# A change to a kernel

A Trainium2 kernel in raw Bass. Each change is traced through the code before it is run; then its result is given, and at the end why.

## The inputs

From the reference program:

~~~python
D_MODEL = 2048
BATCH = 1
SEQ = 256
DEPTH = 2
DEC_BATCH = 8
DEC_SEQ = 4
PAST_LEN = 2048
PAGE_SIZE = 128
N_MIXERS = 2
N_A_LAYERS = (DEPTH + 1) // 2
N_B_LAYERS = DEPTH // 2
A_HEADS = 8
A_DK = D_MODEL // (2 * A_HEADS)
A_DV = D_MODEL // A_HEADS
A_CHUNK = 64
B_EXPAND = 2
B_DINNER = B_EXPAND * D_MODEL
B_HEADDIM = 64
B_HEADS = B_DINNER // B_HEADDIM
B_GROUPS = 8
B_DSTATE = 128
B_DCONV = 4
B_CONV_DIM = B_DINNER + 2 * B_GROUPS * B_DSTATE
B_CHUNK = 128
D_FF = 5632
FFN_CONV = 3
EPS = 1e-6
kernel_name = 'hybrid_mlstm_mamba2_convffn_step'
F32 = jnp.float32
_drawn_inputs = setup_inputs
def setup_inputs(seed: int = 0) -> dict:
    key = jax.random.key(seed)
    ks = iter(jax.random.split(key, 48))
    def nrm(shape, scale):
        return scale * jax.random.normal(next(ks), shape, F32)
    a_cols = 2 * A_HEADS * A_DK + 2 * A_HEADS * A_DV + 2 * A_HEADS
    b_cols = B_DINNER + B_CONV_DIM + B_HEADS
    i_bias = nrm((N_A_LAYERS, A_HEADS), 0.1)
    f_bias = jnp.linspace(3.0, 6.0, A_HEADS, dtype=F32)[None] + nrm((N_A_LAYERS, A_HEADS), 0.1)
    dt0 = jnp.exp(jax.random.uniform(next(ks), (N_B_LAYERS, B_HEADS), F32, math.log(1e-3), math.log(1e-1)))
    b_dt_bias = dt0 + jnp.log(-jnp.expm1(-dt0))
    b_A_log = jnp.log(jax.random.uniform(next(ks), (N_B_LAYERS, B_HEADS), F32, 1.0, 16.0))
    return {
        'x_prompt': nrm((BATCH, SEQ, D_MODEL), 1.0),
        'x_sample': nrm((DEC_BATCH, DEC_SEQ, D_MODEL), 1.0),
        'state_mlstm_C': nrm((N_A_LAYERS, DEC_BATCH, A_HEADS, A_DK, A_DV), 0.3),
        'state_mlstm_n': nrm((N_A_LAYERS, DEC_BATCH, A_HEADS, A_DK), 0.3),
        'state_mlstm_m': nrm((N_A_LAYERS, DEC_BATCH, A_HEADS), 1.0),
        'state_ssm': nrm((N_B_LAYERS, DEC_BATCH, B_HEADS, B_HEADDIM, B_DSTATE), 0.5),
        'state_ssm_conv': nrm((N_B_LAYERS, DEC_BATCH, B_DCONV - 1, B_CONV_DIM), 1.0),
        'state_ffn_conv': nrm((DEPTH, DEC_BATCH, FFN_CONV - 1, 2 * D_FF), 1.0),
        'norm_mix': 1.0 + nrm((DEPTH, D_MODEL), 0.05),
        'norm_ffn': 1.0 + nrm((DEPTH, D_MODEL), 0.05),
        'norm_final': 1.0 + nrm((D_MODEL,), 0.05),
        'a_w_in': nrm((N_A_LAYERS, D_MODEL, a_cols), D_MODEL ** -0.5),
        'a_b_if': jnp.concatenate([i_bias, f_bias], axis=-1),
        'a_w_out': nrm((N_A_LAYERS, A_HEADS * A_DV, D_MODEL), (A_HEADS * A_DV) ** -0.5),
        'b_w_in': nrm((N_B_LAYERS, D_MODEL, b_cols), D_MODEL ** -0.5),
        'b_conv_w': nrm((N_B_LAYERS, B_DCONV, B_CONV_DIM), B_DCONV ** -0.5),
        'b_conv_b': nrm((N_B_LAYERS, B_CONV_DIM), 0.02),
        'b_dt_bias': b_dt_bias,
        'b_A_log': b_A_log,
        'b_D': 1.0 + nrm((N_B_LAYERS, B_HEADS), 0.1),
        'b_norm_w': 1.0 + nrm((N_B_LAYERS, B_DINNER), 0.05),
        'b_w_out': nrm((N_B_LAYERS, B_DINNER, D_MODEL), B_DINNER ** -0.5),
        'f_w_up': nrm((DEPTH, D_MODEL, 2 * D_FF), D_MODEL ** -0.5),
        'f_conv_w': nrm((DEPTH, FFN_CONV, 2 * D_FF), FFN_CONV ** -0.5),
        'f_conv_b': nrm((DEPTH, 2 * D_FF), 0.02),
        'f_w_down': nrm((DEPTH, D_FF, D_MODEL), D_FF ** -0.5),
    }
def setup_inputs(seed=0):
    import zlib
    import numpy as np
    out = dict(_drawn_inputs(seed))
    spreads = {}
    factors = {'f_conv_b': 3.875}
    for name, (base, spread) in spreads.items():
        noise = np.random.default_rng([zlib.crc32(name.encode()), seed]).standard_normal(out[name].shape)
        drawn = base * np.exp(spread * noise) if base else spread * noise
        out[name] = __import__('jax').numpy.asarray(drawn.astype(out[name].dtype))
    for name, factor in factors.items():
        out[name] = (out[name] * factor).astype(out[name].dtype)
    return out
~~~

## The kernel

This version passes the check below. Parts that the changes do not touch are left out, as marked.

~~~python
from contextlib import ExitStack
import numpy as np
import concourse.bass as bass
from concourse import mybir
F32 = mybir.dt.float32
F32R = mybir.dt.float32r
ACT = mybir.ActivationFunctionType
ALU = mybir.AluOpType
P = 128
D_MODEL = 2048
KT = D_MODEL // P
TP, NB, SL = 256, 8, 4
TS = NB * SL
T = TP + TS
# ... lines 15 to 24 left out
SC = TP + P + TS
# ... lines 26 to 37 left out
N_FHALF = 2 * FH + KT
N_BIN = N_F0 + 2 * N_FHALF + 1
# ... lines 40 to 51 left out
class Count:
    def __init__(self, base, *terms):
        self.base, self.terms = base, terms
    def plus(self, n):
        return Count(self.base + n, *self.terms)
    def times(self, n):
        return Count(self.base * n, *[(r, s * n) for r, s in self.terms])
# ... lines 59 to 65 left out
    def value(self):
# ... lines 67 to 70 left out
def wait(eng, sem, count):
    if isinstance(count, int):
        count = Count(count)
    if count.base <= 0:
        return
    eng.wait_ge(sem, count.value)
class Own:
    def __init__(self, eng, sem):
        self.eng, self.sem, self.n = eng, sem, 0
    def mark(self, ins):
        ins.then_inc(self.sem, 1)
        self.n += 1
    def sync(self):
        wait(self.eng, self.sem, self.n)
    def link(self, ins):
        self.mark(ins)
        self.sync()
def trunk(nc, d, o):
    with ExitStack() as ctx:
        def sb(name, shape, dt=F32, stack=ctx):
            return stack.enter_context(nc.sbuf_tensor(name, shape, dt))
        def sem(name):
# ... lines 93 to 99 left out
        ident = sb("ident", [P, P])
        mean_mat = sb("mean_mat", [P, P])
        future = sb("future", [P, SC])
# ... lines 103 to 108 stand in the diff
        b_normw = sb("b_normw", [P, 32, 1])
        b_skip = sb("b_skip", [P, 32, 1])
        b_small = sb("b_small", [64, 2])
        rstd = sb("rstd", [P, T])
        sumsq = sb("sumsq", [P, T])
        work = sb("work", [P, 2, T])
        with ExitStack() as st:
            ones = sb("ones", [P, P], F32, st)
            seg_drop = sb("seg_drop", [8, T], F32, st)
# ... lines 118 to 150 left out
        with ExitStack() as st:
            b_out_hi = sb("b_out_hi", [P, KT, T], F32R, st)
            b_out_lo = sb("b_out_lo", [P, KT, T], F32R, st)
            b_io = sb("b_io", [P, 2, 10, T], F32, st)
            b_sT = sb("b_sT", [P, NB, P], F32, st)
            b_s = sb("b_s", [P, NB, P], F32, st)
            b_sp = sb("b_sp", [P, P], F32, st)
            b_old = sb("b_old", [P, 6, NB * 3], F32, st)
# ... lines 159 to 168 stand in the diff
            b_sel = sb("b_sel", [P, 2, P], F32R, st)
            b_cb = sb("b_cb", [P, SC], F32, st)
            b_dec = sb("b_dec", [P, 2, SC], F32, st)
            b_bt = sb("b_bt", [P, 3, P], F32, st)
            b_x3 = sb("b_x3", [3 * TS, P], F32R, st)
            b_b3 = sb("b_b3", [3 * TS, P], F32R, st)
# ... lines 175 to 183 stand in the diff
        raw_landed = [sem("raw_landed0"), sem("raw_landed1")]
        w_high, w_low, chunk_done, proj_taken, res_added = map(sem, (
            "w_high", "w_low", "chunk_done", "proj_taken", "res_added"))
        consts_in, norm_w_in, y_ready, y_stored = map(sem, (
            "consts_in", "norm_w_in", "y_ready", "y_stored"))
        x_in = [sem(f"x_in{n}") for n in range(4)]
        act_own, dve_own, pool_own, pool_passed, pe_passed = map(sem, (
            "act_own", "dve_own", "pool_own", "pool_passed", "pe_passed"))
        squared, sq_added, mean_ready, var_ready, root_ready = map(sem, (
            "squared", "sq_added", "mean_ready", "var_ready", "root_ready"))
        hn_hi_ready, hn_lo_ready, rstd_ready = map(sem, (
            "hn_hi_ready", "hn_lo_ready", "rstd_ready"))
        a_n_in, ga_exp, ga_onep, ga_ln, ga_logs, ga_rows, ga_turned, ga_done = map(sem, (
            "a_n_in", "ga_exp", "ga_onep", "ga_ln", "ga_logs", "ga_rows", "ga_turned", "ga_done"))
        a_sel_ready, a_scores, a_kv0, a_dlog, a_dexp, a_kv0_tok, a_probs, a_v1, a_v1_tok, a_vmask = map(sem, (
            "a_sel_ready", "a_scores", "a_kv0", "a_dlog", "a_dexp", "a_kv0_tok", "a_probs", "a_v1", "a_v1_tok",
            "a_vmask"))
        a_num, a_htmp, a_hhi, a_hlo, a_cupd, a_cadd, a_cp_ready = map(sem, (
            "a_num", "a_htmp", "a_hhi", "a_hlo", "a_cupd", "a_cadd", "a_cp_ready"))
        a_c_in, a_c_out = [sem("a_c_in0"), sem("a_c_in1")], [sem("a_c_out0"), sem("a_c_out1")]
        a_cp_out, a_nm_out, a_steps, a_otanh, a_klow = map(sem, (
            "a_cp_out", "a_nm_out", "a_steps", "a_otanh", "a_klow"))
        f_old_in, f_prefix, f_tap0, f_tap1, f_conved, f_gated, f_silu, f_prod, f_ahi, f_alo, f_kept, f_new_out = map(sem, (
            "f_old_in", "f_prefix", "f_tap0", "f_tap1", "f_conved", "f_gated", "f_silu", "f_prod", "f_ahi", "f_alo",
            "f_kept", "f_new_out"))
        gb_exp, gb_onep, gb_ln, gb_logs, gb_rows, gb_turned, gb_done, gb_high, gb_low = map(sem, (
            "gb_exp", "gb_onep", "gb_ln", "gb_logs", "gb_rows", "gb_turned", "gb_done", "gb_high", "gb_low"))
        b_old_in, b_prefix, b_tap0, b_taps, b_conved, b_tanh, b_silu, b_kept, b_new_out, b_ztanh, b_zready = map(sem, (
            "b_old_in", "b_prefix", "b_tap0", "b_taps", "b_conved", "b_tanh", "b_silu", "b_kept", "b_new_out",
            "b_ztanh", "b_zready"))
# ... lines 214 to 219 stand in the diff
        b_s_in, b_sT_in, b_s_out, b_sp_out, b_steps, b_xhigh, b_xlow, b_blow = map(sem, (
            "b_s_in", "b_sT_in", "b_s_out", "b_sp_out", "b_steps", "b_xhigh", "b_xlow", "b_blow"))
        def packed(ap):
            return ap[:, TP:T].rearrange("p (b l) -> p b l", l=SL)
        def f_samples(ap):
            return ap[:, TP + 2:FP].rearrange("p (b l) -> p b l", l=SL + 2)
# ... lines 226 to 232 stand in the diff
        block = ctx.enter_context(nc.Block())
        @block.sync
        def _(sp):
            def load(c, src, cols):
                wait(sp, w_low, c.plus(-1))
                sp.dma_start(w_raw[:, c.base % 2, 0:cols], src).then_inc(raw_landed[c.base % 2], 16)
# ... lines 239 to 283 left out
        def _(pe):
            def gemm(c, bank, hi, lo, tiles, first=True, last=True, each=None, at=0, done=True):
                wait(pe, w_low, c.plus(1))
                s, out = c.base % 2, ps[:, bank, 0:T]
                for k, t in enumerate(tiles):
                    if each is not None:
                        each(k)
                    col = slice((at + k) * P, (at + k + 1) * P)
# ... lines 292 to 297 left out
            def mm(out, lhs, rhs, start=True, stop=True):
                return nc.tensor.matmul(out, lhs, rhs, start=start, stop=stop, skip_group_check=True)
# ... lines 300 to 402 left out
            def ffn(layer, c0, n0, ea0, ed0, k):
                norm(k)
                with pe.Fori(0, 2) as h:
                    with pe.Fori(0, FH // 2) as i:
                        for j in range(4):
                            wait(pe, proj_taken, Count(ea0 + j - 3, (h, 2 * FH), (i, 4)))
# ... lines 409 to 426 left out
            def gate_columns_b():
                pe.wait_ge(gb_rows, 1)
                for n, row in enumerate((0, 1, 2)):
# ... lines 430 to 442 stand in the diff
                    turn_blocks(M1, bT)
                    for k in range(4):
                        turn(ps[:, M2, k * P:(k + 1) * P], b_io[:, p, 2 + k, 0:P])
                        m = turn(ps[:, M3, k * P:(k + 1) * P], b_io[:, p, 2 + k, P:TP])
                    m.then_inc(b_cbx, 1)
                if j in (1, 3, 5, 7):
                    k = (j - 1) // 2
                    if j == 1:
                        wait(pe, b_xt_out, u.plus(1))
                        for n in range(4):
                            m = turn(ps[0:TS, M2, n * P:(n + 1) * P], b_io[:, p, 2 + n, TP:T])
                        m.then_inc(b_xs, 1)
                        wait(pe, b_cbx_out, u.plus(1))
                    else:
# ... lines 457 to 481 stand in the diff
                    for half in range(2):
                        mm(ps[:, M0 + half, :], b_x3[:], b_bm[:, 4 * half:4 * half + 4, :])
# ... lines 484 to 494 stand in the diff
                    gemm(c.plus(j), (N_BIN + 10 * p + j) % 4, hn_hi, hn_lo, range(KT))
                    if mixed is not None:
# ... lines 497 to 499 left out
                if mixed is None:
                    pe.wait_ge(gb_done, 1)
                    pe.wait_ge(gb_low, 1)
# ... lines 503 to 522 left out
        def _(act):
            own = Own(act, act_own)
            A = nc.scalar.activation
            def split(c, cols=CH):
                wait(act, raw_landed[c.base % 2], c.half().plus(1).times(16))
                wait(act, chunk_done, c.plus(-1))
                A(w_hi[:, c.base % 2, 0:cols], w_raw[:, c.base % 2, 0:cols], ACT.Copy).then_inc(w_high, 1)
            def norm(k):
                wait(act, var_ready, k + 1)
                A(rstd[:], rstd[:], ACT.Sqrt).then_inc(root_ready, 1)
            def input_high(k, t):
                A(hn_hi[:, t, :], x[:, t, :], ACT.Copy, scale=norm_w[:, k, t:t + 1] if isinstance(t, int)
                  else norm_w[:, k, bass.ds(t, 1)]).then_inc(hn_hi_ready, 1)
            def new_tile(buf, t, added, sq, k):
                wait(act, res_added, added)
                wait(act, sq_added, sq.plus(-1))
                A(work[:, buf, :], x[:, t.value, :], ACT.Square).then_inc(squared, 1)
# ... lines 540 to 599 left out
            def a_mix(u, p, j):
# ... lines 601 to 624 left out
                if j == 3:
                    for e in range(2):
                        wait(act, a_htmp, u.times(2).plus(e + 1))
                        A(a_out_hi[:, u.times(2).plus(e).value, :], a_h[:, e, :], ACT.Copy).then_inc(a_hhi, 1)
                if j == 4:
# ... lines 630 to 632 left out
                    A(a_cp[:], ps[:, M3, 0:A_DV], ACT.Copy).then_inc(a_cp_ready, 1)
# ... lines 634 to 654 left out
            def ffn(layer, c0, ea0, ed0, k):
                first = 2 * FT * layer
                def half(h):
                    last = layer == 1 and h == 1
                    def pair(i, par):
                        m = Count(first // 2 + par).add(h, FH).add(i, 2)
                        for j in range(2):
# ... lines 662 to 665 left out
                            if j == 1:
# ... lines 667 to 670 left out
                                A(packed(th), f_samples(gate)[:, :, 0:SL], ACT.Tanh).then_inc(f_gated, 1)
                            wait(act, proj_taken, n.plus(ea0 + 1))
                            w = lambda tap: f_conv[:, layer, n.value, tap:tap + 1]
                            A(f_u[:, s, 0:FP - 2], f_pad[:, s, 0:FP - 2], ACT.Identity, bias=w(3),
                              scale=w(0)).then_inc(f_tap0, 1)
                        wait(act, f_prod, m.plus(1))
                        A(act_hi[:, Count(par).add(i, 2).value, :], f_act[:, par, :], ACT.Copy).then_inc(f_ahi, 1)
# ... lines 678 to 685 left out
            ffn(0, C_F0, EA_F0, ED_F0, 1)
            split(Count(C_BGATE + 2))
            norm(2)
# ... lines 689 to 706 stand in the diff
                    src = ps[:, M1 if n < 2 else M2, 192 * (n % 2):192 * (n % 2) + 192].rearrange(
# ... lines 708 to 714 stand in the diff
                wait(act, proj_taken, u.times(10).plus(EA_BIN + j + 1))
                n = u.times(6).plus(j)
                if j < 6:
                    wait(act, b_silu, n)
                    w = lambda tap: b_conv[:, n.value, tap:tap + 1]
                    A(b_u[:, 0:BP - 3], b_pad[:, j % 2, 0:BP - 3], ACT.Identity, bias=w(4), scale=w(0)).then_inc(b_tap0, 1)
                else:
# ... lines 722 to 725 left out
                    A(b_th[:, 0:T], b_io[:, p, j, :], ACT.Tanh, scale=0.5).then_inc(b_ztanh, 1)
# ... lines 727 to 732 left out
            def b_mix(u, p, j):
                if j == 1:
                    wait(act, b_cbx, u.plus(1))
                    wait(act, b_wts, u.times(4))
                    wait(act, b_yst, u.times(8))
                    wait(act, b_bmask, u)
                    A(b_cb[:, 0:TP + P], ps[:, M0, 0:TP + P], ACT.Copy)
                    A(b_cb[0:TS, TP + P:SC], ps[0:TS, M0, TP + P:SC], ACT.Copy)
                    A(b_bt[:, 0:2, :], ps[:, M1, 0:2 * P].rearrange("p (b e) -> p b e", b=2), ACT.Copy)
                    for n in (0, 2):
                        A(b_b3[n * TS:(n + 1) * TS, :], ps[0:TS, M1, 2 * P:3 * P], ACT.Copy)
# ... lines 744 to 749 stand in the diff
                    A(b_x3[0:TS, :], b_xw[0:TS, 2, :], ACT.Copy)
                    A(b_x3[TS:2 * TS, :], b_xw[0:TS, 2, :], ACT.Copy).then_inc(b_xhigh, 1)
                if j in (3, 5, 7, 9):
                    k = (j - 3) // 2
                    n = u.times(4).plus(k)
                    wait(act, b_yst, n.times(2).plus(2))
                    wait(act, b_sp_out, n.times(16))
                    A(b_sp[:], ps[:, M3, 0:P], ACT.Copy).then_inc(b_spr, 1)
                    wait(act, b_yg, n.plus(1))
                    A(b_io[:, p, 2 + k, :], b_io[:, p, 6 + k, :], ACT.Square).then_inc(b_gsq, 1)
            def b_group_norm(u, p):
                wait(act, b_gvar, u.plus(1))
                A(b_r[:], b_r[:], ACT.Sqrt).then_inc(b_groot, 1)
                for k in range(4):
                    wait(act, b_gn, u.times(4).plus(k + 1))
                    A(b_out_hi[:, b_place(u, p) + k, :], work[:, k % 2, :], ACT.Copy).then_inc(b_ghi, 1)
# ... lines 766 to 796 left out
        def _(dve):
            own = Own(dve, dve_own)
            V = nc.vector
            STT, TT, TS_ = V.scalar_tensor_tensor, V.tensor_tensor, V.tensor_scalar
            def split(c, cols=CH):
                wait(dve, w_high, c.plus(1))
                s = c.base % 2
                TT(w_lo[:, s, 0:cols], w_raw[:, s, 0:cols], w_hi[:, s, 0:cols].bitcast(F32), ALU.subtract).then_inc(w_low, 1)
            def norm(k):
                wait(dve, mean_ready, k + 1)
                TS_(rstd[:], ps[:, M0, 0:T], EPS, None, ALU.add).then_inc(var_ready, 1)
                wait(dve, root_ready, k + 1)
                V.reciprocal(rstd[:], rstd[:]).then_inc(rstd_ready, 1)
# ... lines 810 to 856 left out
            row = lambda n: a_rows[:, n, :]
# ... lines 858 to 976 left out
            def ffn(layer, c0, n0, ea0, k):
# ... lines 978 to 988 left out
                for s in range(4):
                    V.memset(f_pad[:, s, 0:2], 0.0).then_inc(f_conved, 1)
                norm(k)
                def half(h):
                    last = layer == 1 and h == 1
                    def pair(i, par):
                        m = Count(first // 2 + par).add(h, FH).add(i, 2)
                        for j in range(2):
# ... lines 997 to 1001 left out
                            src = ps[:, (c0 + s) % 4, 0:T]
                            TT(f_pad[:, s, 2:2 + TP], src[:, 0:TP], rstd[:, 0:TP], ALU.mult)
                            TT(f_samples(f_pad[:, s, :])[:, :, 2:], packed(src), packed(rstd), ALU.mult).then_inc(proj_taken, 1)
# ... lines 1005 to 1011 left out
                            wait(dve, proj_taken, n.plus(ea0 + 1))
# ... lines 1013 to 1022 left out
                        TT(packed(prod), packed(prod), f_samples(v)[:, :, 0:SL], ALU.mult).then_inc(f_prod, 1)
                        wait(dve, f_ahi, m.plus(1))
                        t = Count(par).add(i, 2).value
                        TT(act_lo[:, t, :], f_act[:, par, :], act_hi[:, t, :].bitcast(F32), ALU.subtract).then_inc(f_alo, 1)
# ... lines 1027 to 1033 left out
            dve.wait_ge(f_new_out, 16)
            wait(dve, mean_ready, 3)
            for s in range(2):
# ... lines 1037 to 1046 stand in the diff
                    TS_(brow(3), brow(2), 1.0, None, ALU.add).then_inc(gb_onep, 1)
                    dve.wait_ge(gb_onep, 1)
                    own.link(TS_(brow(0), brow(3), -1.0, None, ALU.add))
                    own.link(TT(brow(0), brow(2), brow(0), ALU.subtract))
                    own.link(V.reciprocal(brow(2), brow(3)))
                    own.link(TT(brow(0), brow(0), brow(2), ALU.mult))
                if j == 6:
# ... lines 1054 to 1066 stand in the diff
                wait(dve, chunk_done, c.plus(j + 1))
                src = ps[:, (N_BIN + 10 * p + j) % 4, 0:T]
                if j < 6:
                    wait(dve, b_prefix, u.times(6).plus(j + 1))
                    TT(b_pad[:, j % 2, 3:3 + TP], src[:, 0:TP], rstd[:, 0:TP], ALU.mult)
                    TT(b_samples(b_pad[:, j % 2, :])[:, :, 3:], packed(src), packed(rstd), ALU.mult).then_inc(proj_taken, 1)
                else:
                    TT(b_io[:, p, j, :], src, rstd[:], ALU.mult).then_inc(proj_taken, 1)
            def b_post(u, p, j):
                n = u.times(6).plus(j)
                if j < 6:
                    wait(dve, proj_taken, u.times(10).plus(EA_BIN + j + 1))
# ... lines 1079 to 1081 left out
                    STT(out, pad[:, 1:BP - 2], w(1), out, ALU.mult, ALU.add).then_inc(b_taps, 1)
                    wait(dve, b_taps, n.times(2).plus(1))
                    STT(out, pad[:, 2:BP - 1], w(2), out, ALU.mult, ALU.add).then_inc(b_taps, 1)
                    wait(dve, b_taps, n.times(2).plus(2))
                    STT(out, pad[:, 3:BP], w(3), out, ALU.mult, ALU.add).then_inc(b_conved, 1)
                    wait(dve, b_tanh, n.plus(1))
                    STT(b_io[:, p, j, 0:TP], b_th[:, 0:TP], 1.0, b_u[:, 0:TP], ALU.add, ALU.mult)
                    STT(packed(b_io[:, p, j, :]), b_samples(b_th)[:, :, 0:SL], 1.0, b_samples(b_u)[:, :, 0:SL], ALU.add,
                        ALU.mult).then_inc(b_silu, 1)
# ... lines 1091 to 1097 stand in the diff
            def heads(ap):
                return ap.rearrange("p (h e) -> p h e", e=64)
            def b_mix(u, p, j):
                uv = u.value
                if j == 1:
# ... lines 1103 to 1108 stand in the diff
                    wait(dve, b_cbx_out, u.plus(1))
                    TT(b_b3[TS:2 * TS, :], b_bt[0:TS, 2, :], b_b3[0:TS, :].bitcast(F32), ALU.subtract).then_inc(b_blow, 1)
                if j == 2:
                    wait(dve, b_xs, u.plus(1))
                    TT(heads(b_xdt[0:TS, 2, :]), heads(ps[0:TS, M2, :]),
                       b_dtc[0:TS, uv, 2, :].unsqueeze(2).to_broadcast([TS, 8, 64]), ALU.mult).then_inc(b_xs_out, 1)
                if j in (2, 4, 6, 8):
                    k = (j - 2) // 2
# ... lines 1117 to 1124 stand in the diff
                        STT(b_dec[:, e, TP:TP + P], ps[:, M0 + e, P:TP], col(1, P), future[:, TP:TP + P], ALU.subtract, ALU.max)
                        m = STT(b_dec[0:TS, e, TP + P:SC], ps[0:TS, M0 + e, TP:T], col(2, TS), future[0:TS, TP + P:SC],
                                ALU.subtract, ALU.max)
                    m.then_inc(b_dlog, 1)
            def b_weights(u, j):
                if j in (2, 4, 6, 8):
# ... lines 1131 to 1133 left out
                    TT(b_dec[:], b_dec[:], b_cb[:].unsqueeze(1).to_broadcast([P, 2, SC]), ALU.mult).then_inc(b_wts, 1)
                    wait(dve, b_xhigh, n.plus(1))
                    TT(b_x3[2 * TS:3 * TS, :], b_xw[0:TS, 2, :], b_x3[0:TS, :].bitcast(F32), ALU.subtract).then_inc(b_xlow, 1)
            def b_outputs(u, p, j):
                if j in (3, 5, 7, 9):
# ... lines 1139 to 1148 stand in the diff
                    wait(dve, b_decayed, n.plus(1))
                    for half in range(2):
                        s = b_s[:, 4 * half:4 * half + 4, :]
                        TT(s, s, ps[:, M0 + half, :].rearrange("p (b n) -> p b n", b=4), ALU.add).then_inc(b_sadd, 1)
            def b_group_norm(u, p):
# ... lines 1154 to 1160 stand in the diff
                        wait(dve, b_glo, n.plus(-1))
                    STT(work[:, k % 2, :], b_io[:, p, 6 + k, :], b_normw[:, n.value, 0:1], b_r[:], ALU.mult,
                        ALU.mult).then_inc(b_gn, 1)
                    wait(dve, b_ghi, n.plus(1))
                    t = b_place(u, p) + k
                    TT(b_out_lo[:, t, :], work[:, k % 2, :], b_out_hi[:, t, :].bitcast(F32),
                       ALU.subtract).then_inc(b_glo, 1)
            def b_group(u, p, c, mixed):
                for j in range(10):
# ... lines 1170 to 1179 left out
                        b_outputs(mixed, 1 - p, j + 1)
                    b_post(u, p, j)
                    if mixed is None:
# ... lines 1183 to 1188 stand in the diff
            b_group(Count(1), 1, Count(C_BIN + 10), Count(0))
            with dve.Fori(0, 2) as i:
                for n in range(2):
# ... lines 1192 to 1210 left out
            for t in range(KT):
                STT(x[:, t, :], x[:, t, :], norm_w[:, 4, t:t + 1], rstd[:], ALU.mult, ALU.mult).then_inc(y_ready, 1)
        @block.gpsimd
        def _(pool):
            G = nc.gpsimd
            own = Own(pool, pool_own)
            def until(sem, count):
                wait(pool, sem, count)
                if isinstance(count, Count) and count.terms:
                    pool.sem_inc(pool_passed, 1)
            def add_square(r, buf):
                until(squared, r.plus(1))
                until(sq_added, r)
                G.tensor_tensor(sumsq[:], sumsq[:], work[:, buf, :], ALU.add).then_inc(sq_added, 1)
# ... lines 1225 to 1237 left out
            def a_mix(u, p, j):
                if j == 0:
                    until(a_v1, u)
                    G.tensor_copy(a_sel[:], ident[0:8, bass.ds(u.value, 1)].to_broadcast([8, P])).then_inc(a_sel_ready, 1)
                if j == 1 and not (u.base == A_HEADS - 1 and not u.terms):
                    nxt = u.plus(1)
                    until(a_c_out[1 - p], nxt.half().times(16))
                    pool.dma_start(a_c[:, 1 - p, :, :], d["a_c"][nxt.value]).then_inc(a_c_in[1 - p], 16)
# ... lines 1246 to 1256 left out
            def head(u, p):
# ... lines 1258 to 1267 left out
            def ffn(layer, k):
# ... lines 1269 to 1281 left out
                def half(h):
                    with pool.Fori(0, FH // 2) as i:
                        for s in range(4):
# ... lines 1285 to 1290 left out
                            G.tensor_copy(f_new[:, n.value, 2:].rearrange("p (b k) -> p b k", k=2),
                                          pad[:, :, SL:SL + 2]).then_inc(f_kept, 1)
# ... lines 1293 to 1300 left out
            def load_state(n):
                pool.dma_start(b_sT[:], d["b_sT"][n.value]).then_inc(b_sT_in, 16)
# ... lines 1303 to 1309 left out
            def b_post(u, p, j):
# ... lines 1311 to 1318 left out
                G.tensor_copy(b_new[:, j, 3:].rearrange("p (b k) -> p b k", k=3), pad[:, :, SL:SL + 3]).then_inc(b_kept, 1)
                if j == 5:
                    until(b_prefix, n.plus(1))
                    if u.base < B_GROUPS - 1:
                        pool.dma_start(b_old[:], d["b_old"][u.plus(1).value]).then_inc(b_old_in, 16)
                    until(b_kept, n.plus(1))
                    pool.dma_start(o["bconv"][u.value], b_new[:]).then_inc(b_new_out, 16)
            def b_mix(u, p, j):
                uv = u.value
                def select(k):
                    n = u.times(4).plus(k)
                    until(b_rowsr, n)
                    G.tensor_copy(b_sel[:], head_ident[:, bass.ds(u.times(8).plus(2 * k).value, 2)].unsqueeze(2)
                                  .to_broadcast([P, 2, P])).then_inc(b_selr, 1)
                if j == 0:
                    select(0)
                if j == 1:
                    until(b_cbx_out, u.plus(1))
                    until(b_blow, u.plus(1))
                    G.tensor_tensor(b_bm[:], b_b3[:].bitcast(F32).unsqueeze(1).to_broadcast([3 * TS, NB, P]),
                                    in_batch[:].unsqueeze(2).to_broadcast([3 * TS, NB, P]), ALU.mult).then_inc(b_bmask, 1)
                if j in (2, 4, 6, 8):
                    k = (j - 2) // 2
                    n = u.times(4).plus(k)
                    ch = slice(k * P, (k + 1) * P)
# ... lines 1344 to 1351 left out
                    if k < 3:
                        select(k + 1)
# ... lines 1354 to 1361 stand in the diff
                    n = u.times(4).plus(k)
                    until(b_sadd, n.plus(1).times(2))
# ... lines 1364 to 1369 stand in the diff
                if mixed is not None:
                    b_mix(mixed, 1 - p, 0)
# ... lines 1372 to 1399 left out
def kernel(**inputs):
# ... lines 1401 to 1445 left out
    seg_drop = np.zeros((8, T), np.float32)
    seg_drop[:, starts] = -BIG
    ssm = a["state_ssm"][0].reshape(NB, 32, P, P)
    ins = {
        "x": tiles(x).astype(np.float32, copy=False),
        "ident": np.eye(P, dtype=np.float32),
        "mean_mat": np.full((P, P), 1.0 / D_MODEL, np.float32),
# ... lines 1453 to 1458 stand in the diff
        "f_conv": np.moveaxis(tiles(gate_value(f_tapb)), 1, 2),
        "b_conv": tiles(conv_by_group(b_tapb)),
# ... lines 1461 to 1503 left out
    return tuple(np.ascontiguousarray(v) for v in out)
~~~

## The check

Each version is built for the chip and then run in the instruction-level simulator with its race detector on. The run must end, and the outputs must be finite and agree with the reference within bounds. A version can fail by a data race, a semaphore race, a deadlock, NaN or inf, wrong values, a read of memory that it has not written, or a refusal by the build. The simulator fills memory that was never written with NaN and refuses most reads of bytes that still belong to an earlier tile. The race detector takes semaphore waits and drains, with what follows from them, as order. Queue order serves between TensorE's matmuls and transposes, except in the row-tile case below; on another engine it does not order a compute instruction's write after an earlier compute instruction's read, whatever the distance. It also counts as data races, when nothing orders them, two engines on one PSUM bank and 32-partition quadrant, reads included; two matmuls from different row tiles of one tiling mode into one bank and quadrant; and two Pool instructions in which different Q7 cores both read or both write the same 16 partitions, the cores being counted from each operand's start partition. A wait on an engine's compute instruction covers its earlier compute instructions. Most reads of SBUF or PSUM bytes last written under another tensor's name are refused, padding included.

## Change 1, to the kernel above

~~~diff
--- before.py
+++ after.py
@@ -103,6 +103,7 @@
         seg_keep = sb("seg_keep", [64, T])
         in_batch = sb("in_batch", [3 * TS, NB])
         head_ident = sb("head_ident", [P, 64])
+        fold = sb("fold", [P, TS])
         norm_w = sb("norm_w", [P, 5, KT])
         f_conv = sb("f_conv", [P, 2, 2 * FT, 4])
         b_conv = sb("b_conv", [P, 48, 5])
@@ -159,10 +160,11 @@
             b_new = sb("b_new", [P, 6, (1 + NB) * 3], F32, st)
             b_pad = sb("b_pad", [P, 2, BP], F32, st)
             b_u = sb("b_u", [P, BP], F32, st)
-            b_yi = sb("b_yi", [P, TS], F32, st)
-            b_rows = sb("b_rows", [64, 3, T], F32, st)
+            b_rows = sb("b_rows", [P, 3, T], F32, st)
             b_nac2 = sb("b_nac2", [P, T], F32R, st)
-            b_rsum = sb("b_rsum", [64, TS + 1], F32, st)
+            b_amp = sb("b_amp", [64, 1], F32, st)
+            b_fade = sb("b_fade", [P, 32, NB], F32, st)
+            b_eas = sb("b_eas", [P, 64], F32, st)
             b_nac = sb("b_nac", [P, B_GROUPS, 3, 8], F32, st)
             b_dtc = sb("b_dtc", [P, B_GROUPS, 3, 8], F32, st)
             b_end = sb("b_end", [P, B_GROUPS, 3, 8], F32, st)
@@ -175,9 +177,13 @@
             b_bm = sb("b_bm", [3 * TS, NB, P], F32R, st)
             b_xdt = sb("b_xdt", [P, 3, 4 * P], F32, st)
             b_xw = sb("b_xw", [P, 3, P], F32, st)
-            b_ea = sb("b_ea", [P, TS], F32, st)
         a_h, a_em, b_r = work, sumsq, sumsq
         b_tmp = b_xdt[0:64, 0:2, 0:T]
+        b_ea4 = b_xdt[0:64, 0, 0:P].rearrange("p (j t) -> p j t", j=4)
+        b_spread = b_xdt[0:64, 1, 0:64 * NB]
+        b_cm = b_rows[:, 1, :].rearrange("p (b x) -> p b x", x=TS + SL)
+        b_cm_of = [b_rows[:, 1, TS * b:TS * (b + 1)] for b in range(NB)]
+        b_ys = b_rows[:, 2, 0:P]
         b_th = work[:, :, :].rearrange("p a t -> p (a t)")[:, 0:BP]
         ps = ctx.enter_context(nc.psum_tensor("ps", [P, 8, 512], F32))
         M0, M1, M2, M3 = 4, 5, 6, 7
@@ -214,6 +220,8 @@
         b_cbx, b_cbx_out, b_xt_out, b_xs, b_xs_out, b_bmask, b_selr, b_rowsr, b_dlog, b_dexp, b_wts, b_xwr = map(sem, (
             "b_cbx", "b_cbx_out", "b_xt_out", "b_xs", "b_xs_out", "b_bmask", "b_selr", "b_rowsr", "b_dlog", "b_dexp",
             "b_wts", "b_xwr"))
+        gb_faded, gb_spread, b_cmr, b_yraw, b_ysr, b_gsum = map(sem, (
+            "gb_faded", "gb_spread", "b_cmr", "b_yraw", "b_ysr", "b_gsum"))
         b_yst, b_decayed, b_sadd, b_spr, b_yg, b_gsq, b_gms, b_gvar, b_groot, b_gn, b_ghi, b_glo = map(sem, (
             "b_yst", "b_decayed", "b_sadd", "b_spr", "b_yg", "b_gsq", "b_gms", "b_gvar", "b_groot", "b_gn", "b_ghi",
             "b_glo"))
@@ -226,7 +234,8 @@
         def b_samples(ap):
             return ap[:, TP + 3:BP].rearrange("p (b l) -> p b l", l=SL + 3)
         CONSTS = [(ident, "ident"), (mean_mat, "mean_mat"), (ones, "ones"), (future, "future"), (seg_keep, "seg_keep"),
-                  (seg_drop, "seg_drop"), (in_batch, "in_batch"), (head_ident, "head_ident"), (f_conv, "f_conv"),
+                  (seg_drop, "seg_drop"), (in_batch, "in_batch"), (head_ident, "head_ident"), (fold, "fold"),
+                  (f_conv, "f_conv"),
                   (b_conv, "b_conv"), (b_normw, "b_normw"), (b_skip, "b_skip"), (b_small, "b_small"),
                   (a_small, "a_small")]
         N_CONSTS = 16 * len(CONSTS)
@@ -430,13 +439,17 @@
                     for b in range(3):
                         w = P if b < 2 else TS
                         m = nc.tensor.transpose(ps[0:w, M1 if n < 2 else M2, 192 * (n % 2) + 64 * b:192 * (n % 2) + 64 * b + 64],
-                                                b_rows[:, row, b * P:b * P + w], ident[0:64, 0:64])
-                m.then_inc(gb_turned, 1)
+                                                b_rows[0:64, row, b * P:b * P + w], ident[0:64, 0:64])
+                pe.wait_ge(gb_faded, 1)
+                nc.tensor.transpose(ps[:, M2, 192:256], b_xdt[0:64, 0, 0:P], ident[0:64, 0:64])
+                pe.wait_ge(gb_spread, 1)
+                mm(ps[:, M3, :], mean_mat[0:64, :], b_spread).then_inc(gb_turned, 1)
             def b_mix(u, p, j):
                 bT, cT = b_io[:, p, 0, :], b_io[:, p, 1, :]
                 if j == 0:
                     wait(pe, b_silu, u.plus(1).times(6))
                     wait(pe, b_gvar, u)
+                    wait(pe, b_ysr, u.times(4))
                     wait(pe, b_sadd, u.times(8))
                     wait(pe, b_spr, u.times(4))
                     score_blocks(M0, bT, cT)
@@ -457,25 +470,28 @@
                         wait(pe, b_sadd, u.times(8).plus(2 * k))
                     wait(pe, b_selr, u.times(4).plus(k + 1))
                     mm(ps[:, M0, 0:T], b_sel[:, 0, :], b_nac2[:])
-                    mm(ps[:, M1, 0:T], b_sel[:, 1, :], b_nac2[:])
-                    one_head = b_sel[0:64, :, :].bitcast(F32)
-                    mm(ps[0:64, M1, T:T + TS], one_head[:, 0, 0:64], b_rsum[:, 0:TS])
-                    mm(ps[64:P, M1, T:T + TS], one_head[:, 1, 0:64], b_rsum[:, 0:TS]).then_inc(b_rowsr, 1)
+                    mm(ps[:, M1, 0:T], b_sel[:, 1, :], b_nac2[:]).then_inc(b_rowsr, 1)
+                    wait(pe, b_cmr, u.plus(1))
+                    wait(pe, b_spr, u.times(4).plus(k))
+                    wait(pe, b_sT_in, u.times(4).plus(k + 1).times(16))
+                    for b in range(NB):
+                        g = b % 4
+                        m = mm(ps[TS * g:TS * (g + 1), M3, P:2 * P], b_cm_of[b], b_sT[:, b, :], b < 4, b >= 4)
+                    m.then_inc(b_yraw, 1)
                 if j in (2, 4, 6, 8):
                     k = (j - 2) // 2
-                    ch = slice(k * P, (k + 1) * P)
                     wait(pe, b_wts, u.times(4).plus(k + 1))
                     wait(pe, b_xs_out, u.plus(1))
                     wait(pe, b_yg, u.times(4).plus(k))
-                    wait(pe, b_sT_in, u.times(4).plus(k + 1).times(16))
-                    for b in range(NB):
-                        mm(ps[:, M2, T + SL * b:T + SL * (b + 1)], b_sT[:, b, :], cT[:, TP + SL * b:TP + SL * (b + 1)])
-                    for e in range(2):
-                        rows, hc = slice(64 * e, 64 * (e + 1)), slice(k * P + 64 * e, k * P + 64 * (e + 1))
+                    wait(pe, b_ysr, u.times(4).plus(k + 1))
+                    halves = [(slice(64 * e, 64 * (e + 1)), slice(k * P + 64 * e, k * P + 64 * (e + 1))) for e in range(2)]
+                    for e, (rows, hc) in enumerate(halves):
                         mm(ps[rows, M2, 0:TP], b_xdt[:, 0, hc], b_dec[:, e, 0:TP], True, False)
+                    for e, (rows, hc) in enumerate(halves):
                         mm(ps[rows, M2, P:TP], b_xdt[:, 1, hc], b_dec[:, e, TP:TP + P], False, False)
-                        m = mm(ps[rows, M2, TP:T], b_xdt[0:TS, 2, hc], b_dec[0:TS, e, TP + P:SC], False, True)
-                    m.then_inc(b_yst, 1)
+                    for e, (rows, hc) in enumerate(halves):
+                        mm(ps[rows, M2, TP:T], b_xdt[:, 2, hc], b_dec[:, e, TP + P:SC], False, False)
+                    mm(ps[:, M2, TP:T], b_ys, fold[:], False, True).then_inc(b_yst, 1)
                     wait(pe, b_xlow, u.times(4).plus(k + 1))
                     wait(pe, b_bmask, u.plus(1))
                     wait(pe, b_spr, u.times(4).plus(k))
@@ -484,11 +500,11 @@
                     mm(ps[:, M3, 0:P], b_xw[:, 0, :], b_bt[:, 0, :], True, False)
                     mm(ps[:, M3, 0:P], b_xw[:, 1, :], b_bt[:, 1, :], False, True).then_inc(b_yst, 1)
                 if j == 9:
+                    wait(pe, b_gsum, u.plus(1).times(2))
+                    wait(pe, b_yg, u.plus(1).times(4))
+                    mm(ps[:, M2, 0:T], mean_mat[:], b_io[:, p, 2, :], True, False)
                     wait(pe, b_gsq, u.plus(1).times(4))
-                    wait(pe, b_yg, u.plus(1).times(4))
-                    for k in range(4):
-                        m = mm(ps[:, M2, 0:T], mean_mat[:], b_io[:, p, 2 + k, :], k == 0, k == 3)
-                    m.then_inc(b_gms, 1)
+                    mm(ps[:, M2, 0:T], mean_mat[:], b_io[:, p, 5, :], False, True).then_inc(b_gms, 1)
             def b_group(u, p, c, mixed):
                 for j in range(10):
                     wait(pe, proj_taken, u.times(10).plus(EA_BIN + j - 3))
@@ -689,18 +705,19 @@
             def gates_b(j):
                 if j == 5:
                     wait(act, proj_taken, EA_BGATE + 1)
-                    own.link(A(b_rows[:, 1, :], b_rows[:, 1, :], ACT.Identity, bias=b_small[:, 0:1]))
-                    A(b_rsum[:, TS:TS + 1], b_small[:, 1:2], ACT.Exp)
-                    own.link(A(b_tmp[:, 0, :], b_rows[:, 1, :], ACT.Abs))
-                    A(b_rows[:, 2, :], b_tmp[:, 0, :], ACT.Exp, scale=-1.0).then_inc(gb_exp, 1)
+                    own.link(A(b_rows[0:64, 1, :], b_rows[0:64, 1, :], ACT.Identity, bias=b_small[:, 0:1]))
+                    A(b_amp[:], b_small[:, 1:2], ACT.Exp)
+                    own.link(A(b_tmp[:, 0, :], b_rows[0:64, 1, :], ACT.Abs))
+                    A(b_rows[0:64, 2, :], b_tmp[:, 0, :], ACT.Exp, scale=-1.0).then_inc(gb_exp, 1)
                 if j == 6:
                     act.wait_ge(gb_onep, 1)
                     A(b_tmp[:, 1, :], b_tmp[:, 0, :], ACT.Ln).then_inc(gb_ln, 1)
                 if j == 8:
                     act.wait_ge(gb_logs, 1)
-                    A(b_nac2[0:64, :], b_rows[:, 0, :], ACT.Copy).then_inc(gb_high, 1)
-                    A(b_rows[:, 2, :], b_rows[:, 2, :], ACT.Exp, scale=-1.0)
-                    A(b_rsum[:, 0:TS], b_rows[:, 0, TP:T], ACT.Exp, scale=-1.0).then_inc(gb_rows, 1)
+                    A(b_nac2[0:64, :], b_rows[0:64, 0, :], ACT.Copy).then_inc(gb_high, 1)
+                    A(b_rows[0:64, 2, :], b_rows[0:64, 2, :], ACT.Exp, scale=-1.0).then_inc(gb_rows, 1)
+                    A(b_ea4, b_rows[0:64, 0, TP:T].unsqueeze(1).to_broadcast([64, 4, TS]), ACT.Exp,
+                      scale=-1.0).then_inc(gb_faded, 1)
             def gate_columns_b():
                 act.wait_ge(gb_turned, 1)
                 for n, col in enumerate((b_nac, b_dtc, b_end)):
@@ -708,7 +725,12 @@
                         "p (b g h) -> p g b h", b=3, g=B_GROUPS)
                     for b in range(3):
                         w = P if b < 2 else TS
-                        m = A(col[0:w, :, b, :], src[0:w, :, b, :], ACT.Copy)
+                        A(col[0:w, :, b, :], src[0:w, :, b, :], ACT.Copy)
+                A(b_eas[:], ps[:, M2, 192:256], ACT.Copy)
+                for e in range(2):
+                    rows = slice(64 * e, 64 * (e + 1))
+                    m = A(b_fade[rows, :, :], ps[rows, M3, :].rearrange("p (m e b) -> p e m b", e=2, b=NB)[:, e, :, :],
+                          ACT.Copy, scale=float(D_MODEL))
                 m.then_inc(gb_done, 1)
                 act.wait_ge(gb_done, 1)
             def b_first_tap(u, p, j):
@@ -744,6 +766,14 @@
                     A(b_bt[0:TS, 2, :], ps[0:TS, M1, 2 * P:3 * P], ACT.Copy).then_inc(b_cbx_out, 1)
                 if j in (2, 4, 6, 8):
                     k = (j - 2) // 2
+                    n = u.times(4).plus(k)
+                    wait(act, b_yraw, n.plus(1))
+                    wait(act, b_yst, n.times(2))
+                    for e in range(2):
+                        head = n.times(2).plus(e).value
+                        col = slice(head, head + 1) if isinstance(head, int) else bass.ds(head, 1)
+                        m = A(b_ys[:, 64 * e:64 * (e + 1)], ps[:, M3, P + 64 * e:P + 64 * (e + 1)], ACT.Copy, scale=b_eas[:, col])
+                    m.then_inc(b_ysr, 1)
                     wait(act, b_dlog, u.times(4).plus(k + 1))
                     A(b_dec[:], b_dec[:], ACT.Exp, scale=-1.0).then_inc(b_dexp, 1)
                     wait(act, b_xwr, u.times(4).plus(k + 1))
@@ -1037,10 +1067,11 @@
                 V.memset(b_pad[:, s, 0:3], 0.0).then_inc(b_conved, 1)
             V.memset(b_cb[:], 0.0)
             V.memset(b_dec[:], 0.0)
+            V.memset(b_xdt[:, 2, :], 0.0)
             split(Count(C_BGATE + 2))
             norm(2)
-            TT(b_rows[:, 1, :], ps[0:64, (N_BIN - 1) % 4, 0:T], rstd[0:64, :], ALU.mult).then_inc(proj_taken, 1)
-            brow = lambda n: b_rows[:, n, :] if n < 3 else b_tmp[:, n - 3, :]
+            TT(b_rows[0:64, 1, :], ps[0:64, (N_BIN - 1) % 4, 0:T], rstd[0:64, :], ALU.mult).then_inc(proj_taken, 1)
+            brow = lambda n: b_rows[0:64, n, :] if n < 3 else b_tmp[:, n - 3, :]
             def gates_b(j):
                 if j == 5:
                     dve.wait_ge(gb_exp, 1)
@@ -1054,13 +1085,16 @@
                     dve.wait_ge(gb_ln, 1)
                     own.link(TT(brow(4), brow(4), brow(0), ALU.add))
                     own.link(STT(brow(1), brow(1), 0.0, brow(4), ALU.max, ALU.add))
-                    own.link(TS_(brow(4), brow(1), b_rsum[:, TS:TS + 1], None, ALU.mult))
+                    own.link(TS_(brow(4), brow(1), b_amp[:], None, ALU.mult))
                     own.link(V.tensor_tensor_scan(brow(0), seg_keep[:], brow(4), 0.0, ALU.mult, ALU.add))
                 if j == 9:
                     dve.wait_ge(gb_high, 1)
-                    TT(b_nac2[64:P, :], b_rows[:, 0, :], b_nac2[0:64, :].bitcast(F32), ALU.subtract).then_inc(gb_low, 1)
+                    TT(b_nac2[64:P, :], b_rows[0:64, 0, :], b_nac2[0:64, :].bitcast(F32), ALU.subtract).then_inc(gb_low, 1)
+                    dve.wait_ge(gb_faded, 1)
+                    TT(b_spread.rearrange("p (h b) -> p h b", b=NB), head_ident[0:64, :].unsqueeze(2).to_broadcast([64, 64, NB]),
+                       b_ea4[:, 0, SL - 1:TS:SL].unsqueeze(1).to_broadcast([64, 64, NB]), ALU.mult).then_inc(gb_spread, 1)
                 if j == 7:
-                    own.link(TS_(b_rows[:, 2, 0:TP], b_rows[:, 0, 0:TP], -1.0, b_rows[:, 0, TP - 1:TP], ALU.mult, ALU.add))
+                    own.link(TS_(b_rows[0:64, 2, 0:TP], b_rows[0:64, 0, 0:TP], -1.0, b_rows[0:64, 0, TP - 1:TP], ALU.mult, ALU.add))
                     end = packed(brow(0))[:, :, SL - 1:SL].to_broadcast([64, NB, SL])
                     TT(packed(brow(2)), end, packed(brow(0)), ALU.subtract).then_inc(gb_logs, 1)
             def b_take(u, p, c, j):
@@ -1091,7 +1125,7 @@
                 else:
                     wait(dve, b_ztanh, u.times(4).plus(j - 6 + 1))
                     STT(b_io[:, p, j, :], b_th[:, 0:T], 1.0, b_io[:, p, j, :], ALU.add, ALU.mult).then_inc(b_zready, 1)
-            B_STEPS = 4 * 3 + 1
+            B_STEPS = 4 + 1
             def b_link(u, k, ins):
                 ins.then_inc(b_steps, 1)
                 wait(dve, b_steps, u.times(B_STEPS).plus(k))
@@ -1103,6 +1137,7 @@
                     wait(dve, b_cbx, u.plus(1))
                     wait(dve, b_xwr, u.times(4))
                     wait(dve, b_yst, u.times(8))
+                    V.tensor_copy(b_cm[:, :, 0:SL], packed(b_io[:, p, 1, :])).then_inc(b_cmr, 1)
                     TT(heads(b_xdt[:, 0, :]), heads(ps[:, M2, :]), b_dtc[:, uv, 0, :].unsqueeze(2).to_broadcast([P, 8, 64]), ALU.mult)
                     TT(heads(b_xdt[:, 1, :]), heads(ps[:, M3, :]), b_dtc[:, uv, 1, :].unsqueeze(2).to_broadcast([P, 8, 64]),
                        ALU.mult).then_inc(b_xt_out, 1)
@@ -1117,8 +1152,6 @@
                     n = u.times(4).plus(k)
                     wait(dve, b_rowsr, n.plus(1))
                     wait(dve, b_yst, n.times(2))
-                    wait(dve, b_decayed, n)
-                    V.tensor_copy(b_ea[:], ps[:, M1, T:T + TS])
                     for e in range(2):
                         col = lambda b, w: b_nac[0:w, uv, b, 2 * k + e:2 * k + e + 1]
                         STT(b_dec[:, e, 0:TP], ps[:, M0 + e, 0:TP], col(0, P), future[:, 0:TP], ALU.subtract, ALU.max)
@@ -1139,10 +1172,8 @@
                     k = (j - 3) // 2
                     n = u.times(4).plus(k)
                     wait(dve, b_yst, n.times(2).plus(1))
-                    b_link(u, 3 * k + 1, TT(b_yi[:], ps[:, M2, T:T + TS], b_ea[:], ALU.mult))
                     y = b_io[:, p, 2 + k, :]
-                    b_link(u, 3 * k + 2, STT(y, b_io[:, p, 2 + k, :], b_skip[:, n.value, 0:1], ps[:, M2, 0:T], ALU.mult, ALU.add))
-                    b_link(u, 3 * k + 3, TT(y[:, TP:T], y[:, TP:T], b_yi[:], ALU.add))
+                    b_link(u, k + 1, STT(y, b_io[:, p, 2 + k, :], b_skip[:, n.value, 0:1], ps[:, M2, 0:T], ALU.mult, ALU.add))
                     wait(dve, b_zready, n.plus(1))
                     TT(b_io[:, p, 6 + k, :], y, b_io[:, p, 6 + k, :], ALU.mult).then_inc(b_yg, 1)
                     wait(dve, b_yst, n.times(2).plus(2))
@@ -1154,7 +1185,7 @@
                 wait(dve, b_gms, u.plus(1))
                 TS_(b_r[:], ps[:, M2, 0:T], EPS, None, ALU.add).then_inc(b_gvar, 1)
                 wait(dve, b_groot, u.plus(1))
-                b_link(u, 13, V.reciprocal(b_r[:], b_r[:]))
+                b_link(u, 5, V.reciprocal(b_r[:], b_r[:]))
                 for k in range(4):
                     n = u.times(4).plus(k)
                     if k > 1:
@@ -1183,6 +1214,7 @@
                         gates_b(j)
                 if mixed is None:
                     dve.wait_ge(gb_done, 1)
+                    own.link(V.memset(b_rows[:, 1, :], 0.0))
                 else:
                     b_group_norm(mixed, 1 - p)
             b_group(Count(0), 0, Count(C_BIN), None)
@@ -1354,8 +1386,7 @@
                     until(b_s_out, n.times(16))
                     pool.dma_start(b_s[:], d["b_s"][n.value]).then_inc(b_s_in, 16)
                     until(b_s_in, n.plus(1).times(16))
-                    until(b_dlog, n.plus(1))
-                    dec = b_ea[:].rearrange("p (b l) -> p b l", l=SL)[:, :, SL - 1:SL].to_broadcast([P, NB, P])
+                    dec = b_fade[:, n.value, :].unsqueeze(2).to_broadcast([P, NB, P])
                     G.tensor_tensor(b_s[:], b_s[:], dec, ALU.mult).then_inc(b_decayed, 1)
                 if j in (3, 5, 7, 9):
                     k = (j - 3) // 2
@@ -1364,6 +1395,10 @@
                     pool.dma_start(o["ssm_s"][n.value], b_s[:]).then_inc(b_s_out, 16)
                     if not (u.base == B_GROUPS - 1 and k == 3):
                         load_state(n.plus(1))
+                    if k in (1, 2):
+                        until(b_gsq, n.plus(1))
+                        until(b_gsum, u.times(2).plus(k - 1))
+                        G.tensor_tensor(b_io[:, p, 2, :], b_io[:, p, 2, :], b_io[:, p, 2 + k, :], ALU.add).then_inc(b_gsum, 1)
                     until(b_spr, n.plus(1))
                     pool.dma_start(o["ssm_p"][n.value], b_sp[:]).then_inc(b_sp_out, 16)
             def b_group(u, p, mixed):
@@ -1453,6 +1488,7 @@
         "ones": np.ones((P, P), np.float32),
         "future": future, "seg_keep": seg_keep, "seg_drop": seg_drop,
         "in_batch": np.tile(ss // SL == np.arange(NB)[None, :], (3, 1)).astype(np.float32),
+        "fold": np.tile(np.eye(TS, dtype=np.float32), (4, 1)),
         "head_ident": np.tile(np.eye(64, dtype=np.float32), (2, 1)),
         "norm_w": np.moveaxis(tiles(np.concatenate([a["norm_mix"][0:1], a["norm_ffn"][0:1], a["norm_mix"][1:2],
                                                     a["norm_ffn"][1:2], a["norm_final"][None]])), 1, 2),
~~~

### Trace

1. Hunks in order.
- New constant `fold` [128,32], four stacked 32×32 identities; joins `CONSTS`.
- `b_rows` grows to 128 partitions; `b_yi`, `b_rsum`, `b_ea` go; `b_amp`, `b_fade` [128,32,8], `b_eas` [128,64] come.
- Views: `b_ea4`, `b_spread` in `b_xdt[0:64, 0:2]`; `b_cm`, `b_cm_of` in `b_rows[:,1]`; `b_ys` in `b_rows[:,2]`.
- Six new semaphores.
- PE `gate_columns_b`: transpose into M2[192:256], matmul into M3.
- PE `b_mix`: `b_ysr` wait at j=0; eight matmuls into M3[128:256] at odd j; y group in M2 reordered, closed by `fold`; two-matmul mean at j=9.
- ACT: gate slices, `b_ea4`, `b_eas`, `b_fade`, `b_ys` copies.
- DVE: memsets, `b_spread`, `b_cm` copy, `B_STEPS` 5, `b_ea` copy and `b_decayed` wait removed.
- Pool: decay from `b_fade`, `b_dlog` wait removed, two adds of squares.

2. Shapes. T=288 = 8×36, so `b_cm[b]` starts at 36b. Window b covers 32b..32b+31; block b sits at local 4b..4b+3. Block b-1 ends at 36b-33, before the window; block b+1 starts at local 36+4b, past it. Each window holds one batch. Space: `b_fade` adds 1 KiB, `b_eas` 256 B, `fold` 128 B per partition, about 390 B go; the total cannot be formed.

3. Gate phase. `b_ea4` overlays `brow(3)` (`b_tmp[:,0]`), read last by the DVE at j=5 and ACT `Ln` at j=6. DVE `gb_ln` wait, then `gb_logs` at j=7, and ACT waits `gb_logs` before j=8: ordered. `b_spread` overlays `brow(4)`, whose last use is the linked scan. The PE reads follow `gb_faded` and `gb_spread`. M2[192:256] is free of the n=2 transposes (0:192). `mean_mat[0:64]` times the diagonal spread gives value/2048 on all partitions; `scale=D_MODEL` restores it. Column index h·8+b with h=2m+e matches "(m e b)". `b_eas` partition 32j+t holds exp(-a) for token t, head by column.

4. Memset of `b_rows[:,1,:]` follows `dve.wait_ge(gb_done, 1)`, which follows `gb_turned` and so the PE transposes of row 1. It is linked before the `b_cm` copy. `b_ys` (row 2) is first written by ACT after its own `gb_done` wait.

5. `b_cm` rewrite for group u+1. The DVE waits `b_yst >= 8(u+1)`, raised by PE matmuls after the last `b_yraw` matmuls of group u, which read `b_cm_of`. `b_io[:,p,1]` was written by the DVE, covered through `b_silu` → PE → `b_cbx`. Ordered.

6. Flags of the eight matmuls. `start=b<4`: b=0..3 write quadrants 0..3 of M3, each clearing its own quadrant; b=4..7 add on the same columns. The Trainium skill, "PSUM — Partial Sum Buffer", makes the zero region bank × quadrant written, so the groups are independent. All have K=128 from partition 0, one row tile. The output at partition 96 is column tile 96, among the allowed 0/32/64/96.

7. y group in M2. Both `start` matmuls come first, on quadrants 0-1 and 2-3. Columns 128:256 accumulate. Columns 256:288 have clear bits and are overwritten, then `fold` adds. K=128 reads `b_xdt[32:128,2]` (memset) and `b_dec[32:128,e,384:416]`, which becomes exp(-0)·`b_cb` zeros = 0. `fold` sums the four quadrants, giving tokens of batches g and g+4. The values agree.

8. Does anything else touch M3 while the `b_yraw` matmuls write it?
- ACT `A(b_sp[:], ps[:, M3, 0:P])` of step n-1: closed by `wait(pe, b_spr, 4u+k)`.
- DVE read of M3 for `b_xdt[:,1]` at j=1: PE waits `b_xt_out >= u+1` first at j=1, and that increment sits on the M3 read. Closed.
- ACT `b_ys` reads against the PE write `ps[:, M3, 0:P]` at even j: `wait(pe, b_ysr, n+1)` precedes it.
- Next `b_yraw` against the earlier `b_ys` reads: the same wait, earlier in the PE stream. The j=0 turns have `b_ysr >= 4u`.
- First group against ACT's `b_fade` reads: `pe.wait_ge(gb_done, 1)`.

9. `b_ys` write after the `fold` read of step n-1: ACT waits `b_yst >= 2n`. Two increments per step remain. Closed. `b_sT` reload follows `b_sadd`, downstream of `b_yst`, so after the matmuls that read it; the first load's lines are left out.

10. Removed `until(b_dlog, n+1)` on Pool. Is the first read of `b_fade` ordered after ACT's write? At j=1 Pool waits `b_cbx_out >= 1`, an ACT increment after `gb_done`. Covered. The removed DVE `b_decayed` wait guarded only `b_ea`; `b_outputs` keeps its own.

11. `B_STEPS`: links 1..4 for k, 5 for the reciprocal; five increments per group, waits 5u+k. Consistent.

12. Pool adds. k=1: `b_gsq >= 4u+2` covers squares 0 and 1; `b_gsum >= 2u`. k=2: `b_gsq >= 4u+3`, `b_gsum >= 2u+1` orders the two adds. PE waits `b_gsum >= 2u+2` for slot 2 and `b_gsq >= 4u+4` for slot 5. All operands start at partition 0, so cores match. Of the earlier readers of slot 2, the DVE `y` read is covered by `b_yg` → ACT square → `b_gsq`. Later DVE writes to slots 2..4 come a group later; the DVE passes `b_gms` in `b_group_norm`, which follows `b_gsum`.

13. Cycle of waits. PE odd j needs `b_cmr` (DVE j=1, after `b_cbx` and `b_yst >= 8u`, both earlier on PE), `b_spr >= n` (ACT at j=2k+1, needing `b_yst >= 2n` from PE's previous even j) and `b_sT_in >= 16(n+1)`. That load is issued by Pool at j=2k+1 after `b_sadd >= 2n`. The DVE adds need `b_yst` and `b_decayed`, not this step's `b_rowsr`, so they can run. However PE now writes M0/M1 only after `b_sadd`, as before. ACT at j=2k+2 waits `b_yraw`, then `b_dlog`; PE even j waits `b_wts` and `b_ysr`; ACT raises `b_ysr` before `b_dexp`. Engine skew: DVE runs `b_outputs(mixed, j+1)` inside trip j, before its `b_take` of j+1, and PE reaches mix j+1 after gemm; `proj_taken` lags by three. ACT mix at j needs PE mix j-1, which needs ACT mix j-1 (`b_spr`). The ACT loop order is left out; ACT's `b_spr` at j-1 needs only PE mix j-2, and `w_high` splits for later chunks depend on that placement. Pool's `until(b_gsq)` sits before `until(b_spr)`; `b_gsq` needs `b_yg`, `b_zready` only. `b_sp_out` for n+1 follows. No printed cycle.

14. `V.memset(b_xdt[:, 2, :], 0.0)` stands beside the existing memsets of the same overlay, after `f_new_out` and `mean_ready`. The later DVE write `b_xdt[0:TS,2]` is ordered through `proj_taken` and own links. `b_fade` and `b_eas` are first written after the gate chain, `b_amp` at ACT j=5 after `proj_taken`. `b_fade` is fully written: both halves, all 32×8.

15. DVE `b_spread` inputs both start at partition 0. M2 at gate time: ACT reads after `gb_turned`, the last PE instruction. DVE reads of M1 by `b_dec` and PE writes are unchanged.

16. Weighing. No certain fault appears. The riskiest access is the shared bank M3, where `b_yraw` writes meet ACT reads; `wait(pe, b_spr, 4u+k)`, `b_xt_out` and `wait(pe, b_ysr, n+1)` close it. Remaining risks are SBUF space, the build's acceptance of the partition-96 fp32 output, and the unseen ACT loop order. A pass is expected.

Verdict before the run: it passes the check (chance of passing: 62 in 100).

### Result

The version passed the check.

## Why change 1 passed

A near version failed with a data race:

~~~text
PsumBankConflict: PSUM bank conflict (core 0): PE WRITE(ps) and the earlier Activation READ(ps) both use PSUM bank 7, partitions 0-31, and nothing orders them: the earlier instruction is Activation instruction #784 and engine PE is only synchronized with Activation instructions through #783.
Prior Instruction I-10056 : ACT Activation wait:S[b_yst]>=2 out=[dt.float32@b_sp_set:[[128, 128], [1, 128]]] in=[dt.float32@ps_set+3584:[[4096, 128], [1, 128]], 0, 1, 0] func=ActivationFunctionType.Copy  update:S[b_spr]++1
[cut]
~~~

From that version to this one:

~~~diff
--- before.py
+++ after.py
@@ -473,5 +473,5 @@
                     mm(ps[:, M1, 0:T], b_sel[:, 1, :], b_nac2[:]).then_inc(b_rowsr, 1)
                     wait(pe, b_cmr, u.plus(1))
-                    wait(pe, b_ysr, u.times(4).plus(k))
+                    wait(pe, b_spr, u.times(4).plus(k))
                     wait(pe, b_sT_in, u.times(4).plus(k + 1).times(16))
                     for b in range(NB):
~~~

The weakest place is PSUM bank `M3` (bank 7). The new matmuls write `ps[TS * g:TS * (g + 1), M3, P:2 * P]`, while ACT copies the previous step's state out with `A(b_sp[:], ps[:, M3, 0:P], ACT.Copy).then_inc(b_spr, 1)`. The columns are disjoint, but the check counts two engines on one bank and quadrant as a race. The Trainium skill, "PSUM — Partial Sum Buffer", agrees with the message: different addresses in one bank × quadrant still collide.

`wait(pe, b_spr, u.times(4).plus(k))` before the `for b in range(NB)` loop keeps them apart. For u=0, k=1 it asks `b_spr >= 1`, raised by the copy of step 0.

The near version waited on `b_ysr >= 1` there. ACT raises that at j=2, before the copy at j=3. The message names that copy: output `b_sp`, input offset 3584 = 7×512, `wait:S[b_yst]>=2`. The PE write is cut; partitions 0-31 make it likely the b=0 matmul.

The copy also stood in the kernel before the change. There the next `M3` writes came at even j or j=0, each behind a `b_spr` wait. On the chip: not run.

The trace in hindsight. Step 8 decided it: it set the `b_sp` copy against the `b_yraw` matmuls and closed it with `b_spr >= 4u+k`.

Step 13 is false in "`b_gsq` needs `b_yg`, `b_zready` only": the square also stands behind ACT's waits `b_yst >= 2n+2` and `b_sp_out >= 16n`. The latter comes from Pool's store of step n-1, so no cycle forms. The same step's "ACT's `b_spr` at j-1 needs only PE mix j-2" is false in "only" for the same reason: `wait(act, b_sp_out, n.times(16))` stands before that copy too. Step 15 is false in "PE writes are unchanged": two matmuls into `M1` columns `T:T + TS` were removed.

Steps 9, 13 and 14 rested partly on left-out lines (first `b_sT` load, ACT loop order, SBUF overlays). The pass settles space, the partition-96 output and deadlock for the build and simulator, not for the chip.

To carry over. When a change adds matmuls into unused columns of a PSUM bank that another engine already reads, list every ACT and DVE access to that bank and quadrant. Check that what the PE has waited for covers the latest such read of each engine, for example by the semaphore raised by that read or by a later compute instruction of that engine, and not only the read of its own columns.
